# A change to a kernel

A Trainium2 kernel in raw Bass. Each change is traced through the code before it is run; then its result is given, and at the end why.

## The inputs

From the reference program:

~~~python
D_MODEL = 1024
BATCH = 1
SEQ = 256
DEPTH = 1
RET_HEADS = 4
RET_V_DIM = D_MODEL // 2 // RET_HEADS
RET_QK_DIM = RET_V_DIM // 2
RET_CHUNK = 128
ATT_HEAD_DIM = 64
ATT_HEADS = D_MODEL // 2 // ATT_HEAD_DIM
DILATED_CONFIGS = ((128, 1), (512, 4), (2048, 16))
N_EXPERTS = 16
EC_CAPACITY_FACTOR = 2
D_FF_EXPERT = 2048
RET_QK_W = RET_HEADS * RET_QK_DIM
RET_V_W = RET_HEADS * RET_V_DIM
ATT_W = ATT_HEADS * ATT_HEAD_DIM
MIX_WIDTH = RET_V_W + ATT_W
IN_PROJ_WIDTH = 2 * RET_QK_W + 2 * RET_V_W + 3 * ATT_W
RMS_EPS = 1e-6
GN_EPS = 1e-5
MASK_VALUE = -1e30
DEPTH_2 = 2
P_DIM = 256
D_FF = 2816
ML_HEADS = 4
ML_QK_DIM = 64
ML_V_DIM = 128
ML_CHUNK = 64
SW_Q_HEADS = 8
SW_KV_HEADS = 2
SW_HEAD_DIM = 64
WINDOW = 128
REL_BUCKETS = 32
REL_MAX_DIST = 128
EPS = 1e-6
ML_QK_W = ML_HEADS * ML_QK_DIM
ML_V_W = ML_HEADS * ML_V_DIM
SW_Q_W = SW_Q_HEADS * SW_HEAD_DIM
SW_KV_W = SW_KV_HEADS * SW_HEAD_DIM
_drawn_inputs = setup_inputs
def setup_inputs(seed=0):
    out = dict(first_inputs(seed))
    for name, value in second_inputs(seed + 1).items():
        if name != "x":
            out[name + "_2"] = value
    return out
def setup_inputs(seed=0):
    import zlib
    import numpy as np
    out = dict(_drawn_inputs(seed))
    spreads = {}
    factors = {'g_pre_mix': 3.146,
     'g_post_ffn': 8.0,
     'b_igate_2': 200.0,
     'ml_out_norm_2': 3.366,
     'q_norm_2': 8.0,
     'k_norm_2': 8.0,
     'sinks_2': 198.662,
     'ple_norm_2': 52.507,
     'rel_bias_2': 2.764,
     'ffn2_norm_2': 3.596}
    for name, (base, spread) in spreads.items():
        noise = np.random.default_rng([zlib.crc32(name.encode()), seed]).standard_normal(out[name].shape)
        drawn = base * np.exp(spread * noise) if base else spread * noise
        out[name] = __import__('jax').numpy.asarray(drawn.astype(out[name].dtype))
    for name, factor in factors.items():
        out[name] = (out[name] * factor).astype(out[name].dtype)
    return out
~~~

## The kernel

This version passes the check below. Parts that the changes do not touch are left out, as marked.

~~~python
import numpy as np
import concourse.bass as bass
from concourse import mybir
from contextlib import ExitStack
F32 = mybir.dt.float32
ROUNDED = mybir.dt.float32r
ALU = mybir.AluOpType
ACT = mybir.ActivationFunctionType
AX = mybir.AxisListType
P = 128
D = 1024
TOK = 256
NT = TOK // P
KT = D // P
# ... lines 15 to 25 left out
HALF = D // 2
# ... lines 27 to 30 left out
IN_PIECES = [("ak", 2048), ("aq", 1536), ("av", 2560), ("rqk", 0), ("rv", 512), ("rg", 1024)]
ADA_AFTER = {("rqk", 1): 4, ("rv", 0): 2, ("rv", 1): 6, ("rg", 1): 4}
# ... lines 33 to 42 left out
FIRST_UNIT = {name: 4 * i for i, (name, _) in enumerate(IN_PIECES)}
FIRST_UNIT["out"] = 4 * len(IN_PIECES)
FIRST_UNITS = FIRST_UNIT["out"] + KT
FIRST_SLOT = [POS_IN[name, half] for name, _ in IN_PIECES for half in range(2)] + list(range(POS_WOUT, POS_LAYER))
# ... lines 47 to 124 left out
class InOrder:
    def __init__(self, engine, program):
        self.engine, self.program, self.open = engine, program, False
    def settle(self):
        if self.open:
            self.engine.drain()
            self.open = False
    def wait_ge(self, signal, value):
        self.settle()
        self.program.wait_ge(signal, value)
# ... lines 135 to 143 left out
def build(nc, a, const, skew, mod_rows, out):
    ctx = ExitStack()
    with ctx:
        S = Signals(nc, ctx)
# ... lines 148 to 184 left out
        PS = ctx.enter_context(nc.psum_tensor("PS", [P, 8, 512], F32))
# ... lines 186 to 240 left out
        b_late = Region(5 * D).take(2, 512)
# ... lines 242 to 244 left out
        rg = first.take(NT, HALF)
# ... lines 246 to 253 left out
        rg_tanh = rg
# ... lines 255 to 333 left out
        def _(sp):
# ... lines 335 to 350 left out
            def small_fills(name):
# ... lines 352 to 359 left out
                elif name == "aq":
                    for g in range(4):
                        sp.dma_start(b_late[32 * g:32 * g + 32], a["b_ada"][0, ADA_WIDTH:3 * ADA_WIDTH].rearrange(
                            "(i g n) -> g i n", i=2, g=4)[g].partition_broadcast(32)).then_inc(S["late_full"], 16)
                    sp.dma_start(cst[:, P:NKEPT], const[:, P:NKEPT]).then_inc(S["const_full"], 16)
                elif name == "av":
                    for i, gain in enumerate(("g_post_mix", "g_pre_ffn", "g_post_ffn")):
# ... lines 367 to 372 left out
            for name, col in IN_PIECES:
                for half in range(2):
                    fill(POS_IN[name, half], w_in[:, 4 * half:4 * half + 4, col:col + 512])
                    for _ in range(ADA_AFTER.get((name, half), 0)):
# ... lines 377 to 402 left out
            def group_fills(q, peeled):
                for r in range(GROUP):
                    at = r * EXPERT_SLOTS
                    for part, w in enumerate(("w_gate_e", "w_up_e")):
# ... lines 407 to 420 left out
            for l in range(LAYERS):
# ... lines 422 to 458 left out
                for j, (col, width) in enumerate(Z_PIECES):
                    for half in range(2):
                        fill(POS_LAYER + OFF_Z + 2 * j + half, z[:, 4 * half:4 * half + 4, col:col + width],
# ... lines 462 to 476 left out
        def _(pool):
# ... lines 478 to 486 left out
            def inverse_root(need, turn, src, eps, signal):
                pool.wait_ge(S[need], turn)
                n = src.shape[1]
                nc.gpsimd.tensor_tensor(src, src, eps[:, 0:n], ALU.add)
                nc.gpsimd.drain()
# ... lines 492 to 497 left out
            for i in range(2):
                pool.wait_ge(S["ada_row"], 2 + i)
# ... lines 500 to 511 left out
            def scaled_root(name, scale, l):
                inverse_root("mean_squares", squares_turn(name, l), ms[:, :], eps_rms, "row_roots")
                nc.gpsimd.drain()
# ... lines 515 to 530 left out
        def _(program):
# ... lines 532 to 542 left out
            for i, name in enumerate(("ret_decay_fwd", "ret_decay_bwd")):
# ... lines 544 to 566 left out
            activation(lg_a, lg_a, ACT.Ln, bias=1.0).then_inc(S["lg_ln"], 1)
            first_hi(0)
            act.wait_ge(S["mod_cols"], 1)
            for k in range(KT):
                last = activation(hT[:, k, :], PS[:, k // 2, (k % 2) * TOK:(k % 2) * TOK + TOK], ACT.Identity,
                                  scale=scale_m[:, k:k + 1], bias=shift_m[:, k:k + 1])
                if k % 2 == 0:
                    last = activation(hT_split[:, 0, k, :], hT[:, k, :], ACT.Copy)
                last.then_inc(S["h_rows"], 1)
                if k % 2 == 1 and k < 6:
                    first_hi(k // 2 + 1)
            first_hi(4, 5)
            for h in range(RET_H):
                act.wait_ge(S["decay_arg"], h + 1)
                activation(decay[:, h, :], decay[:, h, :], ACT.Exp).then_inc(S["decay"], 1)
            first_hi(6, 7)
            act.wait_ge(S["piece_done"], 1)
            activation(akT.rearrange("p a n -> p (a n)"), two_banks(4), ACT.Copy).then_inc(S["cols_copied"], 1)
            act.wait_ge(S["rep"], 1)
            activation(rep, PS[0:SW_H, 6, 0:3 * P], ACT.Copy).then_inc(S["rep_copied"], 1)
            first_hi(*range(8, 16))
            def att_exp(h):
                act.wait_ge(S["att_scores"], h + 1)
                for t in range(NT):
                    last = activation(scores[:, h % 2, t * TOK:(t + 1) * TOK], scores[:, h % 2, t * TOK:(t + 1) * TOK],
                                        ACT.Exp, bias=att_stat[:, 0, h, t:t + 1],
                                        accum_out=att_stat[:, 1, h, t:t + 1])
                last.then_inc(S["att_p"], 1)
            def att_copy(h):
                act.wait_ge(S["att_t"], h + 1)
                if h >= 2:
                    act.wait_ge(S["att_av"], h - 1)
                activation(scores[:, 2 + h % 2, :], PS[:, 6, :], ACT.Copy).then_inc(S["att_pT"], 1)
            def gate_tanh(t):
                act.wait_ge(S["rg_done"], t + 1)
                activation(rg_tanh[:, t, :], PS[:, 4 + t, :], ACT.Tanh, scale=0.5).then_inc(S["rg_tanh"], 1)
            att_exp(0)
            att_exp(1)
            att_copy(0)
            att_copy(1)
            act.wait_ge(S["piece_done"], 4)
            activation(qkT.rearrange("p a n -> p (a n)"), two_banks(0), ACT.Copy).then_inc(S["cols_copied"], 1)
            att_exp(2)
            att_exp(3)
            for h in range(2, ATT_H, 2):
                att_copy(h)
                if h == 2:
                    first_hi(16, 17, 18, 19)
                elif h == 6:
                    gate_tanh(0)
                att_copy(h + 1)
                if h + 2 < ATT_H:
                    att_exp(h + 2)
                    att_exp(h + 3)
                if h == 4:
                    first_hi(20, 21, 22, 23)
            def y_hi(bank, k):
# ... lines 624 to 634 stand in the diff
            for t in range(NT):
                act.wait_ge(S["mixed"], t + 1)
                square_sum(two_banks(2 * t), t, ms_post, unread(t))
                if t == 1:
                    act.wait_ge(S["first_T"], 7)
                    activation(hT[:, :, 0:P], two_banks(4).rearrange("p (k n) -> p k n", k=KT), ACT.Copy).then_inc(
                        S["first_hT"], 1)
                act.wait_ge(S["x_mid"], t + 2)
                square_sum(x[:, t, :], t, ms, unread(t))
            activation(hn_split[:, 0, 0, :], hn[:, 0, :], ACT.Copy).then_inc(S["hn_hi"], 1)
            act.wait_ge(S["first_T"], 8)
            activation(hT[:, 0:4, P:TOK], PS[:, 6, :].rearrange("p (k n) -> p k n", k=4), ACT.Copy).then_inc(
                S["first_hT"], 1)
            activation(hn_split[:, 0, 1, :], hn[:, 1, :], ACT.Copy).then_inc(S["hn_hi"], 1)
            act.wait_ge(S["logits"], 1)
            act.wait_ge(S["logits_max"], 1)
            for t in range(NT):
                last = activation(aff[:, t, :], PS[:, 0, NE * t:NE * t + NE], ACT.Exp,
                                    bias=rt_stat[:, 0, t:t + 1], accum_out=rt_stat[:, 1, t:t + 1])
            last.then_inc(S["aff_exp"], 1)
            act.wait_ge(S["gathered"], 1)
            activation(group_rows[:, 0:512], PS[:, 6, :], ACT.Copy).then_inc(S["xeT"], 1)
            program.dma_start(p_("ffn1"), a["ffn1_norm_2"][0].rearrange("(p k) -> p k", k=KT)).then_inc(
                S["gain_full"], 16)
            def hidden_rows(q):
                for r in range(GROUP):
                    before = BIG + q * GROUP_SLOTS + r * EXPERT_SLOTS
                    act.wait_ge(S["big_used"], before + KT // 2)
                    activation(e_tanh, PS[:, 2, :], ACT.Tanh, scale=0.5).then_inc(S["e_tanh"], 1)
                    act.wait_ge(S["e_tr"], q * GROUP + r + 1)
                    activation(e_hT.rearrange("p s n -> p (s n)"), PS[:, 4, :], ACT.Copy).then_inc(S["e_hT"], 1)
                    if r == 0 and isinstance(q, int):
                        act.wait_ge(S["big_used"], before + KT + 1)
                        act.wait_ge(S["xe"], 1)
                        for half in range(2):
                            last = activation(xeT[:, 4 * half:4 * half + 4, 0:P],
                                              PS[:, 6 + half, :].rearrange("p (k n) -> p k n", k=4), ACT.Copy)
                        last.then_inc(S["xeT"], 1)
                    act.wait_ge(S["big_used"], before + EXPERT_SLOTS)
                    activation(Y_e, PS[:, 5, 0:TOK], ACT.Copy).then_inc(S["y_copied"], 1)
                    if r == 0 and isinstance(q, int):
                        for k in range(0, KT, 2):
                            act.wait_ge(S["gathered"], 5 + k + 1)
                            activation(xeT[:, k, P:NE * CAP], PS[:, LATE_BANK[k % 4], 0:NE * CAP - P],
                                       ACT.Copy).then_inc(S["xeT"], 1)
                        act.wait_ge(S["gathered"], 5 + KT)
            hidden_rows(0)
            for q in act.loop(NQ, 1):
                hidden_rows(q)
            for t, (signal, turn) in enumerate((("combined_first", 1), ("combined", 1))):
                act.wait_ge(S[signal], turn)
                square_sum(two_banks(6 * t), t, ms_post, arena[:, 6 * D:7 * D])
            def split_hi(u, weights, slot_pos, first_use, base, fills):
                if u >= UNIT_BUFFERS or base > FIRST_UNITS:
                    act.wait_ge(S["unit_used"], base + (u - UNIT_BUFFERS + 1))
                if first_use:
                    act.wait_ge(S[f"slot{slot_pos % R}_full"], fills + 16 * (slot_pos // R + 1))
# ... lines 692 to 872 left out
        def _(program):
# ... lines 874 to 891 left out
            def ada_row(chunk, bias):
                dve.wait_ge(S["ada_done"], chunk + 1)
                tt(ada_rows[chunk], PS[:, 7, :], bias, ALU.add).then_inc(S["ada_row"], 1)
            dve.wait_ge(S["pre_full"], 80)
            ada_row(0, b_rows)
# ... lines 897 to 903 left out
            def first_lo(*ns):
                for n in ns:
                    dve.wait_ge(S["unit_hi"], n + 1)
                    tt(unit(1, n), first_part(n), unit(0, n).bitcast(F32), ALU.subtract).then_inc(S["unit_split"], 1)
            for k in range(KT):
# ... lines 909 to 911 left out
                tt(hT_split[:, 1, k, :], hT[:, k, :], hT_split[:, 0, k, :].bitcast(F32), ALU.subtract).then_inc(
                    S["first_hT"], 1)
                if k % 2 == 0:
                    first_lo(k // 2)
            first_lo(4, 5)
# ... lines 917 to 924 left out
            first_lo(6, 7, 8, 9)
            for done, b, dst in ((2, 0, aqT), (3, 2, av)):
# ... lines 927 to 929 left out
                if done == 2:
                    first_lo(*range(10, 14))
# ... lines 932 to 935 left out
                dve.wait_ge(S["att_s"], h + 1)
                if h >= 2:
                    dve.wait_ge(S["att_t"], h - 1)
                s_h = scores[:, h % 2, :].rearrange("p (t n) -> p t n", t=NT)
                stt(s_h, PS[:, 4 + h % 2, :].rearrange("p (t n) -> p t n", t=NT), DH ** -0.5, att_bias,
                    ALU.mult, ALU.add)
                dve.run(V.tensor_reduce, att_stat[:, 0, h, :], s_h, AX.X, ALU.max, negate=True).then_inc(S["att_scores"], 1)
            def ret_weight(h):
                dve.wait_ge(S["ret_s"], h + 1)
                stt(decay[:, h, :], PS[:, h % 2, :], RET_DK ** -0.5, decay[:, h, :], ALU.mult,
                    ALU.mult).then_inc(S["ret_w"], 1)
            att_scores(0)
            att_scores(1)
            first_lo(14, 15)
            att_scores(2)
            att_scores(3)
            first_lo(16, 17, 18, 19)
            att_scores(4)
            att_scores(5)
            dve.wait_ge(S["late_full"], 112)
            dve.wait_ge(S["piece_done"], 5)
            dve.run(V.tensor_copy, rv.rearrange("p a n -> p (a n)"),
                    PS[:, 0:2, :].rearrange("p b n -> p (b n)")).then_inc(S["in_copied"], 1)
            ada_row(1, b_late[:, 0, :])
            att_scores(6)
            dve.wait_ge(S["decay"], RET_H)
            ret_weight(0)
            ret_weight(1)
            att_scores(7)
            dve.wait_ge(S["rep_copied"], 1)
            dve.run(V.tensor_copy, rep_kept, rep).then_inc(S["rep_copied"], 1)
            ret_weight(2)
            ret_weight(3)
            first_lo(20, 21, 22, 23)
            dve.wait_ge(S["ret_y"], 1)
            ret_out = PS[:, 0:2, :].rearrange("p t (h d) -> p t h d", h=RET_H)
            by_head = lambda v: v.rearrange("p (t h) -> p t h", t=NT)
            dve.run(V.reduce_sum, by_head(head_mean[:, :]), ret_out, AX.X)
            ts(head_mean[:, :], head_mean[:, :], -1.0 / RET_DV, None, ALU.mult)
            yc = heads(hn[:, :, 0:HALF], RET_H)
            tt(yc, ret_out, wide_of(by_head(head_mean[:, :]), RET_DV), ALU.add).then_inc(S["gn_read"], 1)
            stt(heads(hn[:, :, HALF:D], RET_H), yc, 1.0 / RET_DV, yc, ALU.mult, ALU.mult)
            dve.run(V.reduce_sum, by_head(head_ms[:, :]), heads(hn[:, :, HALF:D], RET_H), AX.X).then_inc(S["var_ret"], 1)
            dve.wait_ge(S["att_p"], ATT_H)
            dve.run(V.reciprocal, att_stat[:, 2, :, :], att_stat[:, 1, :, :])
            dve.wait_ge(S["att_av"], ATT_H)
            tt(heads(hn[:, :, HALF:D], ATT_H), heads(PS[:, 2:4, :], ATT_H),
               wide_of(att_stat[:, 2, :, :].rearrange("p h t -> p t h"), DH), ALU.mult).then_inc(S["y_rows"], 1)
            first_lo(24, 25)
            dve.wait_ge(S["head_roots"], 1)
            tt(yc, yc, wide_of(by_head(head_ms[:, :]), RET_DV), ALU.mult)
            def gated_y(t):
                dve.wait_ge(S["rg_tanh"], t + 1)
                stt(rg[:, t, :], rg_tanh[:, t, :], 1.0, PS[:, 4 + t, :], ALU.add, ALU.mult)
                stt(hn[:, t, 0:HALF], hn[:, t, 0:HALF], 0.5, rg[:, t, :], ALU.mult, ALU.mult).then_inc(S["y_rows"], 1)
            def y_lo(turn, bank, k):
                dve.wait_ge(S["h_rows"], KT + turn)
# ... lines 993 to 1005 stand in the diff
            dve.wait_ge(S["mod_full"], 32)
            tt(mod[:, 2, :], mod[:, 2, :], g_post, ALU.mult)
            stt(mod[:, 4, :], mod[:, 4, :], 1.0, g_pre_f, ALU.add, ALU.mult)
            tt(mod[:, 5, :], mod[:, 5, :], g_post_f, ALU.mult).then_inc(S["x_mid"], 1)
            for t in range(NT):
                dve.wait_ge(S["mean_squares"], norm_turn(f"post{t}"))
                tt(hn[:, t, :], PS[:, 2 * t:2 * t + 2, :].rearrange("p b n -> p (b n)"), mod[:, 2, :], ALU.mult)
                dve.wait_ge(S["row_roots"], norm_turn(f"post{t}"))
                stt(x[:, t, :], hn[:, t, :], ms_post[:, t:t + 1], x[:, t, :], ALU.mult, ALU.add).then_inc(S["x_mid"], 1)
                tt(hn[:, t, :], x[:, t, :], mod[:, 4, :], ALU.mult)
                dve.wait_ge(S["row_roots"], norm_turn(f"moe{t}"))
                stt(hn[:, t, :], hn[:, t, :], ms[:, t:t + 1], mod[:, 3, :], ALU.mult, ALU.add).then_inc(S["h_moe"], 1)
            def add_normed(gate, signal, apart):
                for t in range(NT):
                    dve.wait_ge(S["mean_squares"], norm_turn(f"last{t}"))
                    tt(hn[:, t, :], PS[:, apart * t:apart * t + 2, :].rearrange("p b n -> p (b n)"), gate, ALU.mult)
                    dve.wait_ge(S["row_roots"], norm_turn(f"last{t}"))
                    last = stt(x[:, t, :], hn[:, t, :], ms_post[:, t:t + 1], x[:, t, :], ALU.mult, ALU.add)
                    last.then_inc(S[signal], 1)
            for t in range(NT):
                if t == 1:
                    dve.wait_ge(S["first_T"], 8)
                    dve.run(V.tensor_copy, hT[:, 4:8, P:TOK], PS[:, 7, :].rearrange("p (k n) -> p k n", k=4)).then_inc(
                        S["first_hT"], 1)
                dve.wait_ge(S["hn_hi"], t + 1)
                last = tt(hn_split[:, 1, t, :], hn[:, t, :], hn_split[:, 0, t, :].bitcast(F32), ALU.subtract)
            last.then_inc(S["hn_split"], 1)
            dve.wait_ge(S["logits"], 1)
            dve.run(V.tensor_reduce, rt_stat[:, 0, :], PS[:, 0, 0:NT * NE].rearrange("p (t e) -> p t e", t=NT), AX.X, ALU.max,
                            negate=True).then_inc(S["logits_max"], 1)
            dve.wait_ge(S["aff_exp"], 1)
            dve.run(V.reciprocal, rt_stat[:, 2, :], rt_stat[:, 1, :])
            tt(aff, aff, wide_of(rt_stat[:, 2, :], NE), ALU.mult).then_inc(S["selected"], 1)
            dve.wait_ge(S["select_T"], 1)
            for i in range(CAP // 8):
                left = PS[0:NE, 1, 0:TOK] if i == 0 else affT[0:NE, :]
                dve.run(V.max, top8[0:NE, :], left)
                dve.run(V.match_replace, affT[0:NE, :], top8[0:NE, :], left, -1.0)
            ts(chosen[0:NE, :], affT[0:NE, :], -1.0, None, ALU.is_equal)
            dve.run(V.tensor_tensor_scan, count[0:NE, :], chosen[0:NE, :], zeros[0:NE, :], 0.0, ALU.add, ALU.add)
            tt(affT[0:NE, :], count[0:NE, :], chosen[0:NE, :], ALU.mult).then_inc(S["selected"], 1)
            dve.wait_ge(S["select_T"], 2)
            for first, last_e in ((0, GROUP), (GROUP, NE)):
                for t in range(NT):
                    last = tt(onehot_rounded[:, t, first:last_e, :],
                              con("cap_iota").unsqueeze(1).to_broadcast([P, last_e - first, CAP]),
                              wide_of(PS[:, 2, t * NE + first:t * NE + last_e], CAP), ALU.is_equal)
                last.then_inc(S["selected"], 1)
            dve.wait_ge(S["gathered"], 2)
            dve.run(V.tensor_copy, group_rows[:, 512:D], PS[:, 7, :]).then_inc(S["xeT"], 1)
            for half in range(2):
                dve.wait_ge(S["gathered"], 2 + half + 1)
                last = dve.run(V.tensor_copy, xe[:, 4 * half:4 * half + 4, :],
                               PS[:, 6 + half, :].rearrange("p (k n) -> p k n", k=4)[:, :, 0:CAP])
            last.then_inc(S["xe"], 1)
            for t in range(NT):
                last = tt(gated[:, t, :, :], onehot_rounded[:, t, :, :].bitcast(F32), wide_of(aff[:, t, :], CAP), ALU.mult)
# ... lines 1063 to 1091 left out
            def row_of_roots(name, turn):
                dve.wait_ge(S["root_row"], turn)
# ... lines 1094 to 1149 left out
            def add_rows(name, scale, signal, l, off, between=None):
                bank = 0 if name == "mixed" else 4
                for t in range(NT):
# ... lines 1153 to 1158 left out
                    stt(x[:, t, :], PS[:, bank + 2 * t:bank + 2 * t + 2, :].rearrange("p b n -> p (b n)"), scale(t),
                        x[:, t, :], ALU.mult, ALU.add).then_inc(S[signal], 1)
            by_root = lambda t: ms_scaled[:, t:t + 1]
            for l in range(LAYERS):
# ... lines 1163 to 1198 left out
                for i, dst in enumerate((sq[:, :, 384:512], sk, sv)):
# ... lines 1200 to 1330 left out
                def gated_rows(t, gate, bank):
                    stt(gate[:, t, :], gate[:, t, :], 1.0, PS[:, bank:bank + 2, :].rearrange("p b n -> p (b n)"),
# ... lines 1333 to 1385 left out
        def _(pe):
# ... lines 1387 to 1389 left out
            def transpose_rows(name, src, need, l, alone=tuple(range(KT))):
                def turn(ks, t):
# ... lines 1392 to 1396 left out
                turn(alone, 0)
                pe.wait_ge(S[need], NT * l + 2)
                for b in range(4):
                    turn([k for k in (b, b + 4) if k not in alone], 0) if b not in alone else None
                    turn((b, b + 4), 1).then_inc(S["turned"], 1)
# ... lines 1402 to 1406 left out
                last.then_inc(S["root_row"], 1)
            hT_tile = lambda k, t: hT[:, k, t * P:(t + 1) * P]
            pe.wait_ge(S["c_wide"], 1)
            def ada_product(i):
                chunk, k = i // KT, i % KT
                full(POS_ADA[i])
                for g in range(4):
                    last = mm(PS[32 * g:32 * g + 32, 7, :], c_wide[:, k, :],
                              slot(POS_ADA[i], SLOT)[:, 512 * g:512 * g + 512], start=(k == 0), stop=(k == KT - 1),
                              tile_position=(0, 32 * g))
                last.then_inc(S["slot_used"], 1)
            def ada_products(first, n):
                for i in range(first, first + n):
                    if i == 2 * KT:
                        pe.wait_ge(S["ada_row"], 2)
                    ada_product(i)
                    if i % KT == KT - 1:
                        pe.drain().then_inc(S["ada_done"], 1)
            for i in range(4):
                ada_product(i)
            pe.wait_ge(S["ident_full"], 16)
            pe.wait_ge(S["xn"], NT)
            for k in range(KT):
                for t in range(NT):
                    last = nc.tensor.transpose(PS[:, k // 2, (k % 2) * TOK + t * P:(k % 2) * TOK + (t + 1) * P],
                                               hn[:, t, k * P:(k + 1) * P], ident)
            last.then_inc(S["first_T"], 1)
            ada_products(4, 4)
            pe.wait_ge(S["pre_full"], 80)
            nc.tensor.transpose(PS[:, 5, 0:KT], g_pre_rows, ident[0:KT, 0:KT])
            pe.wait_ge(S["ada_row"], 1)
            for j in range(4):
                last = nc.tensor.transpose(PS[:, 6, j * P:(j + 1) * P], ada_rows[0][:, j * P:(j + 1) * P], ident)
            last.then_inc(S["first_T"], 1)
            def split_mm(out, lhs, rhs, start, stop, **flags):
                passes = [mm(out, lhs[i], rhs[j], start=start and i + j == 0, stop=stop and i == 1, **flags)
                          for i, j in ((0, 0), (0, 1), (1, 0))]
                return passes[0], passes[-1]
            h_rows = lambda k, t: [hT_split[:, i, k, t * P:(t + 1) * P] for i in range(2)]
            def take_first(n):
                pe.wait_ge(S["unit_split"], n + 1)
            def in_units(name, half):
                for n in (FIRST_UNIT[name] + 2 * half, FIRST_UNIT[name] + 2 * half + 1):
                    for kk in range(2):
                        yield n, kk, 2 * (n - FIRST_UNIT[name]) + kk, [unit(i, n, 2, 512)[:, kk, :] for i in range(2)]
            def in_columns(name, bank, half):
                for n, kk, k, w in in_units(name, half):
                    if kk == 0:
                        take_first(n)
                    if name == "ak":
                        pe.wait_ge(S["first_hT"], k + 1)
                    for part in range(4):
                        first_, last = split_mm(
                            PS[:, bank + part // 2, (part % 2) * TOK:(part % 2) * TOK + TOK],
                            [v[:, part * P:(part + 1) * P] for v in w], [hT_split[:, i, k, :] for i in range(2)],
                            start=(k == 0 and part % 2 == 0), stop=(k == KT - 1 and part % 2 == 1), skip_group_check=True)
                        if n % 2 == 1 and kk + part == 0:
# ... lines 1464 to 1471 stand in the diff
                        first_, last = split_mm(PS[:, bank + t, :], h_rows(k, t), w, start=(k == 0), stop=(k == KT - 1))
                        if n % 2 == 1 and kk + t == 0:
                            first_.then_inc(S["slot_used"], 1)
                    if kk == 1 and 1 in tiles:
                        last.then_inc(S["unit_used"], 1)
                return last
            def piece_end():
                pe.drain().then_inc(S["piece_done"], 1)
            for half in range(2):
                in_columns("ak", 4, half)
            piece_end()
            pe.wait_ge(S["relb_full"], 32)
            mm(PS[0:SW_H, 6, 0:3 * P], relb[:, :], bucket[0:BUCKETS + 1, :], start=True, stop=True).then_inc(S["rep"], 1)
            for half in range(2):
                in_columns("aq", 0, half)
            piece_end()
            for half in range(2):
                in_rows("av", 2, half)
            piece_end()
            pe.wait_ge(S["cols_copied"], 1)
            pe.wait_ge(S["in_copied"], 1)
            def att_s(h):
                lo = 64 * (h % 2)
                for t in range(NT):
                    last = mm(PS[:, 4 + h % 2, t * TOK:(t + 1) * TOK], aqT[lo:lo + 64, h // 2, t * P:(t + 1) * P],
                              akT[lo:lo + 64, h // 2, :], start=True, stop=True)
                last.then_inc(S["att_s"], 1)
            def att_turn(h):
                pe.wait_ge(S["att_p"], h + 1)
                if h >= 1:
                    pe.wait_ge(S["att_pT"], h)
                for st in range(NT):
                    for t in range(NT):
                        last = nc.tensor.transpose(PS[:, 6, st * TOK + t * P:st * TOK + (t + 1) * P],
                                                   scores[:, h % 2, t * TOK + st * P:t * TOK + (st + 1) * P], ident)
                last.then_inc(S["att_t"], 1)
            def att_av(h):
                pe.wait_ge(S["att_pT"], h + 1)
                for t in range(NT):
                    for st in range(NT):
                        last = mm(PS[:, 2 + t, h * DH:(h + 1) * DH],
                                  scores[:, 2 + h % 2, st * TOK + t * P:st * TOK + (t + 1) * P],
                                  av[:, st, h * DH:(h + 1) * DH], start=(st == 0), stop=(st == NT - 1))
                last.then_inc(S["att_av"], 1)
            def ret_s(h):
                lo = 64 * (h % 2)
                for st in range(NT):
                    last = mm(PS[:, h % 2, st * TOK:(st + 1) * TOK], qkT[lo:lo + 64, 2 + h // 2, st * P:(st + 1) * P],
                              qkT[lo:lo + 64, h // 2, :], start=True, stop=True)
                last.then_inc(S["ret_s"], 1)
            pe.wait_ge(S["rep_copied"], 1)
            att_s(0)
            att_s(1)
            in_columns("rqk", 0, 0)
            pe.wait_ge(S["in_copied"], 2)
            for h in range(ATT_H):
                att_turn(h)
                if h % 2 == 1 and h + 2 < ATT_H:
                    att_s(h + 1)
                    att_s(h + 2)
                if h >= 1:
                    att_av(h - 1)
                if h == 0:
                    in_columns("rqk", 0, 1)
                    piece_end()
                elif h == 1:
                    ada_products(8, 4)
                elif h == 2:
                    pe.wait_ge(S["cols_copied"], 2)
                    in_rows("rv", 0, 0)
                    ada_products(12, 2)
                elif h == 3:
                    in_rows("rv", 0, 1)
                    piece_end()
                    ada_products(14, 2)
                elif h == 4:
                    pe.wait_ge(S["in_copied"], 3)
                    ret_s(0)
                    ret_s(1)
                elif h == 5:
                    ada_products(16, 4)
                    for g in (2, 3):
                        pe.wait_ge(S["ret_w"], g - 1)
                        ret_s(g)
                elif h == 6:
                    pe.wait_ge(S["ret_w"], RET_H)
                    for t in range(NT):
                        for g in range(RET_H):
                            for st in range(NT):
                                last = mm(PS[:, t, g * P:(g + 1) * P], decay[:, g, st * TOK + t * P:st * TOK + (t + 1) * P],
                                          rv[:, st, g * P:(g + 1) * P], start=(st == 0), stop=(st == NT - 1))
                    last.then_inc(S["ret_y"], 1)
                    in_rows("rg", 4, 0, (0,))
                    in_rows("rg", 4, 1, (0,)).then_inc(S["rg_done"], 1)
# ... lines 1566 to 1573 stand in the diff
            def y_turns(first, bank):
                for k in range(first, first + 4):
                    for t in range(NT):
                        last = y_turn(k, t, bank)
                    if k % 2 == 1:
                        last.then_inc(S["first_T"], 1)
            def out_rows(t, ks):
                for k in ks:
                    n = FIRST_UNIT["out"] + OUT_ORDER.index(k)
                    if t == 0:
                        take_first(n)
                    for half in range(2):
                        first_, last = split_mm(PS[:, 2 * t + half, :], h_rows(k, t),
                                                [unit(i, n)[:, 512 * half:512 * half + 512] for i in range(2)],
                                                start=(k == 4), stop=(k == 3))
                        if t + half == 0 and n % 2 == 1:
                            first_.then_inc(S["slot_used"], 1)
                    if t == 1:
                        last.then_inc(S["unit_used"], 1)
                return last
# ... lines 1594 to 1602 stand in the diff
            pe.wait_ge(S["first_hT"], KT + 4)
            out_rows(0, range(4)).then_inc(S["mixed"], 1)
            out_rows(1, range(4))
            pe.drain().then_inc(S["mixed"], 1)
            def moe_turn(t):
                pe.wait_ge(S["h_moe"], t + 1)
                for k in range(KT):
                    last = nc.tensor.transpose(PS[:, 4 + 2 * t + k // 4, (k % 4) * P:(k % 4 + 1) * P], hn[:, t, k:D:KT], ident)
                last.then_inc(S["first_T"], 1)
            def logits(t):
                pe.wait_ge(S["first_hT"], KT + 5 + 2 * t)
                for k in range(KT):
                    last = mm(PS[:, 0, t * NE:(t + 1) * NE], hT_tile(k, t), w_router[:, k, :], start=(k == 0),
                              stop=(k == KT - 1))
                return last
            moe_turn(0)
            pe.wait_ge(S["router_full"], 16)
            pe.wait_ge(S["const_full"], 48)
            logits(0)
            moe_turn(1)
            logits(1).then_inc(S["logits"], 1)
            pe.wait_ge(S["selected"], 1)
            for t in range(NT):
                last = nc.tensor.transpose(PS[0:NE, 1, t * P:(t + 1) * P], aff[:, t, :], ident)
            last.then_inc(S["select_T"], 1)
            pe.wait_ge(S["selected"], 2)
            for t in range(NT):
                last = nc.tensor.transpose(PS[:, 2, t * NE:(t + 1) * NE], affT[0:NE, t * P:(t + 1) * P],
                                           ident[0:NE, 0:NE])
            last.then_inc(S["select_T"], 1)
            pe.wait_ge(S["hn_split"], 1)
            pe.wait_ge(S["selected"], 3)
            def gather(out, k, first, last_e):
                for t in range(NT):
                    for i in range(2):
                        last = mm(out, hn_split[:, i, t, k:D:KT],
                                  onehot_rounded[:, t, first:last_e, :].rearrange("p e c -> p (e c)"),
                                  start=(t + i == 0), stop=(t + i == NT))
                return last
            for half in range(2):
                for t in range(NT):
                    for i in range(2):
                        last = mm(PS[:, 6 + half, :], onehot_rounded[:, t, 0:GROUP, :].rearrange("p e c -> p (e c)"),
                                  hn_split[:, i, t, 512 * half:512 * half + 512], start=(t + i == 0), stop=(t + i == NT))
                last.then_inc(S["gathered"], 1)
            pe.wait_ge(S["xeT"], 2)
            for k in range(KT):
                last = nc.tensor.transpose(PS[:, 6 + k // 4, (k % 4) * P:(k % 4 + 1) * P], group_rows[:, k:D:KT], ident)
                if k % 4 == 3:
                    last.then_inc(S["gathered"], 1)
            def gather_rest():
                pe.wait_ge(S["selected"], 4)
                pe.wait_ge(S["xeT"], 3)
                for k in range(KT):
                    if k == 4:
                        pe.wait_ge(S["xeT"], 3 + 4)
                    gather(PS[:, LATE_BANK[k % 4], 0:NE * CAP - P], k, GROUP, NE).then_inc(S["gathered"], 1)
                pe.wait_ge(S["xeT"], 3 + KT)
                for bank in LATE_BANK:
                    last = mm(PS[:, bank, 0:2], zeros[0:1, 0:P], zeros[0:1, 0:2], start=True, stop=False,
# ... lines 1663 to 1665 left out
            def combine(e, signals=(None, None)):
                pe.wait_ge(S["GT_group"], e + 1)
                pe.wait_ge(S["y_copied"], e + 1)
                for turn in range(2):
                    if turn == 1:
                        last.then_inc(S["gathered"], 1)
                        pe.wait_ge(S["gathered"], 5 + KT + 2 * e + 2)
                    for t in range(NT):
                        for n in range(2):
                            g = 2 * n + (t + turn) % 2
# ... lines 1676 to 1679 left out
                        if turn == 1 and signals[t] is not None:
# ... lines 1681 to 1735 left out
            for l in range(LAYERS):
# ... lines 1737 to 1743 left out
                def halves_product(us, first_k, n_k, width, outs, turn=None, by_bank=1):
                    per_unit = half_slot(0, width)[1] // width
                    for n, u in enumerate(us):
                        take(u)
                        for kk in range(per_unit):
                            k = first_k + n * per_unit + kk
                            if turn is not None:
                                pe.wait_ge(S["hT"], KT * turn + (k + 1))
                            w = [unit(i, u, per_unit, width)[:, kk, :] for i in range(2)]
                            for m, (out_, lhs, rhs) in enumerate(outs(w, k)):
# ... lines 1754 to 1762 left out
                def rows_split(off, n_k, banks, k_at=0, turn=None, last_k=None):
                    halves_product(stage_units(off, n_k // 2, 0, last_k), 0, n_k, D, lambda w, k: [
                        (PS[:, banks + 2 * t + n, :], hT_rows(k_at + k, t), columns(w, 512 * n, 512 * n + 512))
                        for t in range(NT) for n in range(2)], turn)
                def tile_rows(us, ks, t, n_k, bank, lhs, turn=None):
                    for k, u in zip(ks, us):
                        if t == 0:
                            take(u)
                            if turn is not None:
                                pe.wait_ge(S["hT"], KT * turn + (k + 1))
                        for n in range(2):
                            first, last = split_mm(PS[:, bank + n, :], lhs(k, t),
# ... lines 1775 to 1781 left out
                def rows_by_tile(off, turn, bank):
                    rows_split(off, KT, bank, turn=turn, last_k=4)
                    us = stage_units(off, 4, 4, KT)
                    tile_rows(us, range(4, KT), 0, KT, bank, hT_rows, turn).then_inc(S["rows_done"], 1)
                    tile_rows(us, range(4, KT), 1, KT, bank + 2, hT_rows)
                def ffn(off, hidden, base, turn, name):
                    def first_up(base, turn):
                        pe.wait_ge(S["unit_split"], base + 2 * off + 2)
                        for k in range(KT):
                            pe.wait_ge(S["hT"], KT * turn + (k + 1))
# ... lines 1792 to 1798 left out
                    def up(c, base):
                        for part in range(2):
                            n = 2 * off + gate_unit(c) + part
                            pe.wait_ge(S["unit_split"], base + (n + 1))
                            for k in range(KT):
# ... lines 1804 to 1808 left out
                                else:
                                    bank = 2 * (c % 2) + part
                                    first = mm(PS[:, bank, :].rearrange("p (i n) -> p i n", i=2), w[0], hT_split[:, :, k, :],
                                               start=(k == 0), stop=False, skip_group_check=True)
                                    last = mm(PS[:, bank, 0:TOK], w[1], hT_split[:, 0, k, :], start=False,
# ... lines 1814 to 1817 left out
                    def down(c, hidden, base):
# ... lines 1819 to 1821 left out
                        for t in range(NT):
                            for half in range(2):
                                first, last = split_mm(
                                    PS[:, 4 + 2 * t + half, :],
                                    [hid_split[:, i, c % 2, t * P:(t + 1) * P] for i in range(2)],
                                    [unit(i, n)[:, 512 * half:512 * half + 512] for i in range(2)],
                                    start=False, stop=False, skip_group_check=True)
                                if t + half == 0 and c % 2 == 1:
# ... lines 1830 to 1833 left out
                    first_up(base, turn)
# ... lines 1835 to 1851 left out
                def ple_up(t, n, bank):
                    for j in range(2):
                        last = mm(PS[:, bank, :], pT[:, j, t * P:(t + 1) * P],
# ... lines 1855 to 1860 left out
                def piece(j, outs, first=0, last=4, turn=None, by_bank=1):
                    halves_product(stage_units(OFF_Z + 2 * j, 2, first, last), 2 * first, KT, Z_PIECES[j][1], outs,
                                   turn, by_bank)
                def z_rows(bank, lo, hi):
                    return lambda w, k: [(PS[:, bank + t, 0:hi - lo], hT_rows(k, t), columns(w, lo, hi))
                                         for t in range(NT)]
                piece(0, lambda w, k: [(PS[:, 6 + part // 2, (part % 2) * TOK:(part % 2 + 1) * TOK],
                                        columns(w, part * P, (part + 1) * P), hT_cols(k))
                                       for part in range(4)], turn=turned_turn("mix", l), by_bank=2)
# ... lines 1870 to 1962 left out
                def branch_T(src, lo, bank):
                    for k in range(4):
                        for t in range(NT):
                            last = nc.tensor.transpose(
                                PS[:, bank + k // 2, (k % 2) * TOK + t * P:(k % 2) * TOK + (t + 1) * P],
# ... lines 1968 to 2015 left out
                for n in range(2):
                    for k, u in enumerate(wb):
# ... lines 2018 to 2080 left out
~~~

## The check

Each version is built for the chip and then run in the instruction-level simulator with its race detector on. The run must end, and the outputs must be finite and agree with the reference within bounds. A version can fail by a data race, a semaphore race, a deadlock, NaN or inf, wrong values, a read of memory that it has not written, or a refusal by the build. The simulator fills memory that was never written with NaN and refuses most reads of bytes that still belong to an earlier tile.

## Change 1, to the kernel above

~~~diff
--- before.py
+++ after.py
@@ -624,11 +624,13 @@
                 activation(hT_split[:, 0, k:k + 2, :].rearrange("p k n -> p (k n)"), PS[:, bank, :], ACT.Copy).then_inc(
                     S["h_rows"], 1)
             first_hi(24, 25, 26)
-            gate_tanh(1)
             for turn, (bank, k) in enumerate(((0, 4), (1, 6), (4, 0), (5, 2))):
                 act.wait_ge(S["first_T"], 3 + turn)
+                if turn == 1:
+                    act.wait_ge(S["rg_done"], 2)
                 y_hi(bank, k)
                 if turn == 1:
+                    gate_tanh(1)
                     first_hi(27)
             first_hi(28, 29, 30, 31)
             unread = lambda t: scores[:, 2 * t:2 * t + 2, :].rearrange("p a n -> p (a n)")
@@ -993,13 +995,13 @@
                 tt(hT_split[:, 1, k:k + 2, :].rearrange("p k n -> p (k n)"), PS[:, bank, :],
                    hT_split[:, 0, k:k + 2, :].rearrange("p k n -> p (k n)").bitcast(F32), ALU.subtract).then_inc(
                     S["first_hT"], 1)
+            ada_row(2, b_late[:, 1, :])
             y_lo(1, 0, 4)
+            first_lo(26)
             y_lo(2, 1, 6)
-            first_lo(26)
             gated_y(0)
             first_lo(27)
             gated_y(1)
-            ada_row(2, b_late[:, 1, :])
             y_lo(3, 4, 0)
             y_lo(4, 5, 2)
             first_lo(28, 29, 30, 31)
@@ -1464,8 +1466,10 @@
                             first_.then_inc(S["slot_used"], 1)
                     if kk == 1:
                         last.then_inc(S["unit_used"], 1)
-            def in_rows(name, bank, half, tiles=range(NT)):
+            def in_rows(name, bank, half, tiles=range(NT), of=(0, 1)):
                 for n, kk, k, w in in_units(name, half):
+                    if n % 2 not in of:
+                        continue
                     if kk == 0 and 0 in tiles:
                         take_first(n)
                     for t in tiles:
@@ -1566,8 +1570,8 @@
                 else:
                     in_rows("rg", 4, 0, (1,))
             att_av(ATT_H - 1)
-            in_rows("rg", 4, 1, (1,))
-            pe.drain().then_inc(S["rg_done"], 1)
+            ada_products(20, 4)
+            in_rows("rg", 4, 1, (1,), (0,))
             def y_turn(k, t, bank):
                 return nc.tensor.transpose(PS[:, bank + (k % 4) // 2, (k % 2) * TOK + t * P:(k % 2) * TOK + (t + 1) * P],
                                            hn[:, t, k * P:(k + 1) * P], ident)
@@ -1594,9 +1598,12 @@
             pe.wait_ge(S["gn_read"], 1)
             pe.wait_ge(S["y_rows"], 1)
             y_turns(4, 0)
-            ada_products(20, 4)
+            in_rows("rg", 4, 1, (1,), (1,))
+            pe.drain().then_inc(S["rg_done"], 1)
+            pe.wait_ge(S["first_hT"], KT + 1)
+            out_rows(0, range(4, 6))
             pe.wait_ge(S["first_hT"], KT + 2)
-            out_rows(0, range(4, KT))
+            out_rows(0, range(6, KT))
             pe.wait_ge(S["y_rows"], 3)
             y_turns(0, 4)
             out_rows(1, range(4, KT))
~~~

### Trace

1. The diff, hunk by hunk.
- ACT: `gate_tanh(1)` moves from before the y loop into turn 1, after `y_hi(1, 6)`. A wait on `rg_done` 2 precedes that `y_hi`. Touches `hT_split[:, 0]` and banks 0, 1 and 5.
- DVE: `ada_row(2, ...)` moves ahead of `y_lo(1, 0, 4)`, and `first_lo(26)` moves ahead of `y_lo(2, 1, 6)`. Touches bank 7, `ada_row` and `unit_split`.
- PE `in_rows`: new argument `of`, which filters units by `n % 2`.
- PE after `att_av(7)`: `ada_products(20, 4)` comes here, then only the even unit of rg half 1, tile 1. The drain with `rg_done` leaves.
- PE after `y_turns(4, 0)`: the odd unit of rg, the drain with `rg_done`, a wait on `first_hT` KT+1, `out_rows(0, range(4, 6))`, the KT+2 wait, `out_rows(0, range(6, KT))`.

2. The `of` filter. `FIRST_UNIT["rg"]` is 20, so half 1 has n = 22 (k = 4, 5) and n = 23 (k = 6, 7). With `(0,)` unit 22 runs, and with `(1,)` unit 23. Bank 5 gets start at k = 0 (h = 7) and stop at k = 7. Between them come ada products in bank 7 and transposes in banks 0 and 1. Per the PSUM page of the Trainium skill, a first-in-group flag clears bits only in its own 2 KiB bank, so the partial sum in bank 5 survives. Each unit still increments `unit_used` once, in order 23, 24.

3. Does `y_hi` overwrite `hT_split` while rg still reads it? Turn 0 writes k = 4, 5 after `first_T` 3. The count is 2 before `y_turns(4, 0)`, and the transpose of k = 5 makes it 3. Unit 22 was issued before those transposes, and the Trainium skill's TensorE page says matmuls start and complete in program order, so its reads are over. Turn 1 writes k = 6, 7, which unit 23 reads after the transposes. The added `act.wait_ge(S["rg_done"], 2)` stands before that `y_hi`. On DVE, `y_lo(1)` and `y_lo(2)` wait for `h_rows` KT+1 and KT+2, so they follow the respective `y_hi`. This hazard is covered.

4. The gate. `gate_tanh(1)` reads bank 5 after `rg_done` 2. `gated_y(1)` waits for `rg_tanh` 2. `y_turns(0, 4)` overwrites banks 4 and 5 only after `y_rows` 3, which is 1 from attention plus 2 from `gated_y`. Bank 5 is safe.

5. Ada. The drains at i = 7, 15, 23 give `ada_done` 1, 2, 3, and `ada_row(2)` waits for 3. `ada_products(20, 4)` no longer follows the `gn_read` and `y_rows` waits, so `ada_done` 3 no longer waits for them. The bank 7 group began at i = 16 after `ada_row` 2 and simply continues. `slot_used` for rg half 1 fires on tile 0 of unit 23 at h = 6, before the four ada increments, so position order holds. Where `ada_rows[2]` and the later `mod` rows lie is in lines left out, so nothing is decided there.

6. Could the new waits form a cycle? After its ada products, PE reaches `rg_done` 2 needing only `gn_read` and `y_rows` 1, both issued by DVE before `first_lo(24, 25)` and `ada_row(2)`. ACT's `first_hi(24, 25, 26)` may need `unit_used` up to some count set by `UNIT_BUFFERS`, which is left out. If it is 4, unit 26 needs 23, given by unit 22 before `y_turns`, and unit 27 needs 24, given by unit 23 before `rg_done`. A larger value asks for less. ACT then passes turn 1, and DVE gets `h_rows` KT+2. No cycle appears.

7. The split output product. `first_hT` stands at KT before the y phase, so KT+1 means that `y_lo(1, 0, 4)` has finished. That releases bank 0 and `hT_split` k = 4, 5. Which banks does `out_rows(0, range(4, 6))` write? Its target is `PS[:, 2 * t + half, :]` with t = 0: half 0 is bank 0, half 1 is bank 1. For k = 4 the flag is `start=(k == 4)`, so bank 1 is overwritten outright.

8. What does bank 1 hold then? `y_turn(k, t, 0)` writes `PS[:, bank + (k % 4) // 2, ...]`: k = 4, 5 go to bank 0, k = 6, 7 to bank 1. The readers of bank 1 are ACT's `y_hi(1, 6)` and DVE's `y_lo(2, 1, 6)`. The latter is the instruction that raises `first_hT` to KT+2. Before the change the KT+2 wait preceded every `out_rows`, ordering both readers before the overwrite.

9. Does another wait order them? PE's own sequence is the drain with `rg_done`, the KT+1 wait, then `take_first` in `out_rows`. `OUT_ORDER` is left out. Start at k = 4 and stop at k = 3 point to 4, 5 being units 24 and 25, split by `first_lo(24, 25)` before either `y_lo`. Even unit 26 is split before `y_lo(2)`. So `unit_split` supplies no order. ACT begins `y_hi(1, 6)` only after `rg_done` 2, just when PE becomes free to go on. DVE's read of bank 1 comes later still, after `h_rows` KT+2. PE's write of bank 1 for k = 4 needs neither.

10. The consequence. A TensorE write and ScalarE and VectorE reads hit the same bank and partitions with no ordering. The PSUM page treats simultaneous access as a collision. If PE wins, the transposed k = 6, 7 are lost too.

11. The remaining part, `out_rows(0, range(6, KT))` behind KT+2, is properly ordered for its operands and banks.

12. Weighing. The bank 1 overwrite is unordered on every schedule, and the race detector should report it before any output is compared. Wrong values would be the secondary effect. No deadlock was found. The forecast is a data race on PSUM bank 1 between `out_rows(0, range(4, 6))` and `y_hi(1, 6)` / `y_lo(2, 1, 6)`.

Verdict before the run: it fails with a data race (chance of passing: 4 in 100).

### Result

The version failed with a data race.

~~~text
PsumBankConflict: PSUM bank conflict (core 0): PE WRITE(PS) and the earlier Activation READ(PS) both use PSUM bank 1, partitions 0-31, and nothing orders them: the earlier instruction is Activation instruction #89 and engine PE is only synchronized with Activation instructions through #88.
Prior Instruction I-1400 : ACT Activation wait:S[rg_done]>=2 out=[dt.float32r@hT_split_50_set+1536:[[4096, 128], [1, 512]]] in=[dt.float32@PS_set+512:[[4096, 128], [1, 512]], 0, 1, 0] func=ActivationFunctionType.Copy  update:S[h_rows]++1
Current Instruction I-6946 :  PE Matmult out=[dt.float32@PS_set+512:[[4096, 128], [1, 512]]] in=[dt.float32r@units_49_set+512:[[8192, 128], [1, 512]], dt.float32r@hT_split_50_set+1024:[[4096, 128], [1, 128]]] start_tensor_calc=True stop_tensor_calc=False tile_size=(128, 128) tile_position=(0, 0) 
~~~

## Trying a fix

Steps 7 to 10 found this: PE matmult I-6946 is the k = 4, half 1 product of `out_rows(0, range(4, 6))`, overwriting PSUM bank 1. I-1400, ACT's #89, is `y_hi(1, 6)`, still reading it; PE is synchronized only through #88.

~~~diff
--- before.py
+++ after.py
@@ -1582,10 +1582,10 @@
                     if k % 2 == 1:
                         last.then_inc(S["first_T"], 1)
-            def out_rows(t, ks):
+            def out_rows(t, ks, halves=(0, 1)):
                 for k in ks:
                     n = FIRST_UNIT["out"] + OUT_ORDER.index(k)
                     if t == 0:
                         take_first(n)
-                    for half in range(2):
+                    for half in halves:
                         first_, last = split_mm(PS[:, 2 * t + half, :], h_rows(k, t),
                                                 [unit(i, n)[:, 512 * half:512 * half + 512] for i in range(2)],
@@ -1602,6 +1602,7 @@
             pe.drain().then_inc(S["rg_done"], 1)
             pe.wait_ge(S["first_hT"], KT + 1)
-            out_rows(0, range(4, 6))
+            out_rows(0, range(4, 6), (0,))
             pe.wait_ge(S["first_hT"], KT + 2)
+            out_rows(0, range(4, 6), (1,))
             out_rows(0, range(6, KT))
             pe.wait_ge(S["y_rows"], 3)
~~~

After KT+1 only bank 0 is written, whose readers have finished. Bank 1 starts with k = 4 after KT+2, behind both its readers. Each bank keeps its order of k and its start and stop; `slot_used` still fires once for odd units on half 0, and `unit_used` only on tile 1. The remaining risk is the earlier third `ada_row`, whose consumers and memory lie in left-out lines and may hide a second race. Chance of passing: 84 in 100.

The patched version passed the check.

The run confirms that holding half 1 of k = 4, 5 until after the `first_hT` KT+2 wait cures the fault in the simulator; the patched version was not run on a chip. Half 0 of k = 4, 5 keeps its early start, and only the early start of half 1 is given up. The feared second race through the earlier third `ada_row`, a doubt about left-out lines, did not show. No other place had to be changed for the check to pass. The words "still reading it" in the try go beyond the message, which reports that nothing orders the two accesses, not that the read was still running.

## Why change 1 failed

Two engines on one PSUM bank and quadrant have to be ordered. The rule is in the message and on the Trainium skill's PSUM page, by which simultaneous access raises an error and corrupts reads. In the passing kernel the KT+2 wait, raised by bank 1's last reader, preceded every `out_rows`. A chip would be exposed to harm (not run).

The trace in hindsight. The forecast was right. Steps 7 to 9 decided it, and they hold. Step 9 inferred from the left-out `OUT_ORDER` that 4, 5 are units 24 and 25; the run confirms that k = 4 opens bank 1 and that its `take_first` does not order the write. The race would be there with unit 24, 25 or 26 for k = 4. With unit 27, `take_first` would order the write after both readers, because `first_lo(27)` follows `y_lo(2, 1, 6)`. Step 6 supposed a value for the left-out `UNIT_BUFFERS`, and step 5 left the places of `ada_rows[2]` and `mod` open. The patched version keeps both the moved ada work and the new waits, so in the simulator those doubts close. The race against `y_lo(2, 1, 6)`, named in steps 8 and 9, is not in the message, but it follows from the code; the patch orders that read too.

To carry over. When one wait is split so that part of a product starts earlier, check the output banks as well as the operands: each early matmul has to be ordered, by its own wait or through an earlier one, after every earlier access that another engine makes to the bank and quadrants it writes.
